# A change to a kernel

A Trainium2 kernel in raw Bass. Each change is traced through the code before it is run; then its result is given, and at the end why.

## The inputs

From the reference program:

~~~python
D_MODEL = 1024
BATCH = 1
SEQ = 512
DEPTH = 1
CONV_CH = D_MODEL // 2
CONV_WIDTH = 31
MLA_HEADS = 8
QK_NOPE = D_MODEL // 16
QK_ROPE = D_MODEL // 32
V_DIM = D_MODEL // 16
Q_LORA = 3 * D_MODEL // 8
KV_LORA = D_MODEL // 4
N_BRANCH = 2
IN_COLS = 2 * CONV_CH + Q_LORA + KV_LORA + QK_ROPE + N_BRANCH * D_MODEL
MEM_LEN = 256
X_HEADS = 4
X_HEAD_DIM = D_MODEL // 8
D_FF = 4 * D_MODEL
Q_BLOCK = 128
ROPE_THETA = 10000.0
EPS = 1e-6
CHUNK = 128
A_WIDTH = D_MODEL
A_GROUPS = 8
A_GROUP_DIM = A_WIDTH // A_GROUPS
N_HEADS = 16
HEAD_DIM = 64
B_WIDTH = N_HEADS * HEAD_DIM
DILATED_PATTERNS = ((128, 1), (512, 4), (2048, 16))
BLOCK = 128
N_BRANCHES = 2
NEG_INF = -1e30
IN_COLS_2 = 3 * A_WIDTH + 4 * B_WIDTH + N_BRANCHES * D_MODEL
_drawn_inputs = setup_inputs
def setup_inputs(seed=0):
    out = dict(first_inputs(seed))
    for name, value in second_inputs(seed + 1).items():
        if name != "x":
            out[name + "_2"] = value
    return out
def setup_inputs(seed=0):
    import zlib
    import numpy as np
    out = dict(_drawn_inputs(seed))
    spreads = {}
    factors = {'norm_mix_g': 6.6,
     'conv_b': 3.83,
     'conv_ln_g': 6.507,
     'conv_ln_b': 7.825,
     'q_norm_g': 8.0,
     'kv_norm_g': 8.0,
     'norm_xattn_g': 8.0,
     'norm_mem_g': 8.0,
     'norm_mlp_g': 8.065,
     'final_norm_g': 2.682,
     'b_s_2': 8.232,
     'g_v_2': 25.124}
    for name, (base, spread) in spreads.items():
        noise = np.random.default_rng([zlib.crc32(name.encode()), seed]).standard_normal(out[name].shape)
        drawn = base * np.exp(spread * noise) if base else spread * noise
        out[name] = __import__('jax').numpy.asarray(drawn.astype(out[name].dtype))
    for name, factor in factors.items():
        out[name] = (out[name] * factor).astype(out[name].dtype)
    return out
~~~

## The kernel

This version passes the check below. Parts that the changes do not touch are left out, as marked.

~~~python
from contextlib import ExitStack
import numpy as np
import concourse.bass as bass
from concourse import mybir
F32 = mybir.dt.float32
F32R = mybir.dt.float32r
I32 = mybir.dt.int32
ALU = mybir.AluOpType
ACT = mybir.ActivationFunctionType
AX_X = mybir.AxisListType.X
P = 128
S = 512
D = 1024
DT = D // P
QT = S // P
MEM = 256
CONV = 512
CT = CONV // P
TAPS = 31
PAD = TAPS - 1
HEADS = 8
NOPE, ROPE, VD = 64, 32, 64
# ... lines 23 to 25 left out
EPS = 1e-6
BIG = 1e30
PAIRS = 8
# ... lines 29 to 33 left out
VECS = [("norm_mix_g", 8), ("conv_b", 4), ("conv_ln_g", 4), ("conv_ln_b", 4), ("q_norm_g", 3), ("kv_norm_g", 2),
        ("norm_xattn_g", 8), ("norm_mem_g", 8), ("norm_mlp_g", 8), ("final_norm_g", 8), ("g_norm_2", 8),
        ("g_v_2", 8), ("g_final_2", 8)]
COL, NVEC = {}, 0
for _name, _n in VECS:
    COL[_name] = NVEC
# ... lines 40 to 54 stand in the diff
SQ0, SUMMED, _t, _s = {}, {}, 0, 0
for _name, _n in NORMS:
    SQ0[_name] = _t
    _t, _s = _t + _n, _s + (1 if _name in ADDED else _n)
    SUMMED[_name] = _s
# ... lines 60 to 78 left out
class Idx:
# ... lines 80 to 83 left out
    def times(self, m, k=0):
        v = self.static * m + k
        return v if self.i is None else v + (self.per * m) * self.i
    def v(self):
        return self.times(1)
# ... lines 89 to 91 left out
    def slot(self, m):
        assert self.per % m == 0
        return self.static % m
def build(nc, a, out):
    ctx = ExitStack()
    with ctx:
        def sem(name):
            return ctx.enter_context(nc.semaphore(name))
        def sb(name, shape, dt=F32, stack=ctx):
            return stack.enter_context(nc.sbuf_tensor(name, shape, dt))
        def bank(name):
            return ctx.enter_context(nc.psum_tensor(name, [P, 512], F32))
        lin = [bank("lin0"), bank("lin1")]
        sc = [bank("sc0"), bank("sc1"), bank("sc2")]
        tr = [bank("tr0"), bank("tr1")]
        ob = bank("ob")
        uh = sb("uh", [P, DT, S], F32R)
        ul = sb("ul", [P, DT, S], F32R)
# ... lines 110 to 114 left out
        conv = sb("conv", [P, CT + 1, S + PAD], stack=st)
# ... lines 116 to 121 left out
        st.enter_context(nc.sbuf_tensor("low_half", [P, 16 * S], F32))
# ... lines 123 to 142 left out
        vh = sb("vh", [P, DT, S], F32R, st)
        vl = sb("vl", [P, DT, S], F32R, st)
        av = sb("av", [P, PAIRS, S], stack=st)
# ... lines 146 to 149 left out
        wh = sb("wh", [P, 4, 1024], F32R)
        wl = sb("wl", [P, 4, 1024], F32R)
# ... lines 152 to 159 left out
        small = sb("small", [P, 80])
        logit = sb("logit", [P, 1280])
# ... lines 162 to 164 left out
        vtok = sb("vtok", [P, QT, P])
        ta, tb, tc, td, te = (sb(n, [P, S]) for n in ("ta", "tb", "tc", "td", "te"))
        bias = sb("bias", [P, S])
# ... lines 168 to 172 left out
        std, rstd = small[:, 4:8], small[:, 8:12]
# ... lines 174 to 184 left out
        pa = sb("pa", [P, 1280], stack=st)
        pb = sb("pb", [P, 384], stack=st)
# ... lines 187 to 197 left out
        ybh, ybl = uh, ul
# ... lines 199 to 201 left out
        atok = sb("atok", [P, QT, P])
        cq = gates[:, 11:16, :]
        acc, z = conv[:, 0:CT, 0:S], conv[:, 1:CT + 1, :]
        ws, bsb = ya[:, PAIRS - 1, 0:P], ya[:, PAIRS - 1, P:2 * P]
        mlp_scale = logit[:, 0:S]
# ... lines 207 to 212 stand in the diff
        sum_h, sum_x1, sum_gate, gate_sq = qt, kt, logit[:, S:2 * S], logit[:, 0:S]
        mem_landed, vecs_landed, taps_landed, consts_landed, pos_landed = (
            sem(n + "_landed") for n in ("mem", "vecs", "taps", "consts", "pos"))
        x_landed = [sem(f"x{q}_landed") for q in range(QT)]
        xsq_made, x_turned = sem("xsq_made"), sem("x_turned")
        x_std, x_rstd, xn_made = sem("x_std"), sem("x_rstd"), sem("xn_made")
        raw_landed = [sem("raw0_landed"), sem("raw1_landed")]
        swapped_landed, gating_landed = sem("swapped_landed"), sem("gating_landed")
        hi_made, lo_made = sem("hi_made"), sem("lo_made")
        chunk_entered = sem("chunk_entered")
# ... lines 223 to 230 left out
        std_made, rstd_made, diag_made, bc_ready = (sem(n) for n in ("std_made", "rstd_made", "diag_made", "bc_ready"))
        u_made, u_high, u_low = sem("u_made"), sem("u_high"), sem("u_low")
        kr_ready, kr_placed = sem("kr_ready"), sem("kr_placed")
        z_made, tap_done = sem("z_made"), sem("tap_done")
        vtr_ready, vtok_placed = sem("vtr_ready"), sem("vtok_placed")
        bias_made = sem("bias_made")
        second_scores_ready = sem("second_scores_ready")
        probs_scaled, turned_ready = sem("probs_scaled"), sem("turned_ready")
        turned_act, turned_dve = sem("turned_copied_scalar"), sem("turned_copied_vector")
# ... lines 240 to 243 left out
        m_made, m_high, m_low = sem("merged_made"), sem("merged_high"), sem("merged_low")
# ... lines 245 to 251 left out
        x1_made = sem("x1_made")
# ... lines 253 to 258 left out
        fin_scaled_vector, fin_scaled_scalar = sem("fin_scaled_vector"), sem("fin_scaled_scalar")
        sq_added, conv_added = sem("sq_added"), sem("conv_added")
        added_summed, gating_made = sem("added_summed"), sem("gating_made")
        gv_made, gvt_ready, atok_placed = sem("gv_made"), sem("gvt_ready"), sem("atok_placed")
        ws_masked, wst_ready, wst_placed = sem("ws_masked"), sem("wst_ready"), sem("wst_placed")
        mix_ready, mix_read, ya_made = sem("mix_ready"), sem("mix_read"), sem("ya_made")
# ... lines 265 to 271 stand in the diff
                eng.wait_ge(s, v)
        def now(eng, v):
            return v if isinstance(v, int) else eng.snap(eng.to_reg(v))
        def phase(name, per_c=0, per_j=0, i=None):
            return Idx(CHUNK0[name], per_c, i), Idx(JOB0[name], per_j, i)
        def col(name, k=0):
            return cols[:, COL[name] + k:COL[name] + k + 1]
        def evacuated(eng, j):
            eng.wait_ge(lin_freed[j.slot(2)], (j + 2).half())
# ... lines 281 to 288 left out
        BC_READ.update(conv=(y_norm, CT), mem=(mem_scaled, 1), mlp=(mlp_scaled, 1), second=(rbc_made, 1),
                       final=(x1_made, DT))
        NTOK = {"mem": MEM}
        WIDTH = {"q": QLORA, "kv": KVLORA, "conv": CONV}
# ... lines 293 to 298 left out
        SCORES_AT = [1, 1, 2, 3]
        FIRST, SECOND = [tr[0], tr[0], tr[1], ob], [sc[0], sc[0], sc[1], sc[2]]
        TURNED = ([(tr[0], 0), (tr[1], 0), (ob, 0), (tr[1], 384)], [(sc[0], 0), (sc[1], 0), (sc[2], 0), (sc[2], 256)])
        WEIGHTS = ([qt[:, 0:512], kt[:, 0:384], pts[:, 0:256], kt[:, 384:512]],
                   [pt[:, 0:512], pt[:, 512:896], pts[:, 256:512], pts[:, 512:640]])
        FIRST_WEIGHTS = ([pa[:, 0:512], pa[:, 512:896], pa[:, 896:1152], pa[:, 1152:1280]],
# ... lines 305 to 307 left out
        def _(sp):
            def view(w):
                return w.rearrange("(k p) m -> p k m", p=P)
            def place(c, k, m):
                at = now(sp, (c + -1).v())
                if not isinstance(at, int):
                    sp.wait_ge(lo_made, 1)
                wait(sp, lo_made, at)
                return raw[:, c.slot(2), 0:k * m].rearrange("p (k m) -> p k m", k=k)
            def load(c, w, first, k, m):
                src = view(w)[:, :, bass.ds(now(sp, first), m)]
                sp.dma_start(place(c, k, m), src).then_inc(raw_landed[c.slot(2)], 16)
            def load_rope(c, w, first, rope, k):
                half = ROPE // 2
                src, second, front = (view(w)[:, :, bass.ds(now(sp, at), n)] for at, n in
# ... lines 323 to 327 left out
            def stream(name, w, first, k, m):
                with sp.Fori(0, COUNTS[name][0] // 4) as i:
                    c, _ = phase(name, 4, 0, i)
                    for n in range(4):
                        load(c + n, w, first + m * n + (m * 4) * i, k, m)
# ... lines 333 to 337 left out
            c, _ = phase("latent")
# ... lines 339 to 347 left out
            with sp.Fori(0, 2) as i:
                c, _ = phase("conv", 4, 0, i)
                for m in range(4):
                    load(c + m, w_in, (m % 2) * CONV + (m // 2) * P + (2 * P) * i, DT, P)
            with sp.Fori(0, HEADS) as i:
                c, _ = phase("heads", 4, 0, i)
# ... lines 354 to 359 left out
            c, _ = phase("w_out")
            for m in range(DT):
                if m == 2:
                    sp.wait_ge(m_made, DT)
                    sp.dma_start(memtok[:], a["mem"][0].rearrange("(q p) n -> p q n", p=P)).then_inc(mem_landed, 16)
# ... lines 365 to 368 left out
            for half in range(2):
                stream(f"up{half}", a["w_mlp1"][0], half * FF // 2, DT, P)
                with sp.Fori(0, 4) as i:
                    c, _ = phase(f"down{half}", 4, 0, i)
# ... lines 373 to 376 left out
            with sp.Fori(0, PAIRS) as i:
                c, _ = phase("pairs", 8, 0, i)
                for m, first in enumerate((3, 4, 5, 0, 2, 6, 7, 8)):
                    load(c + m, w_in2, first * D + P * i, DT, P)
                    if m == 3:
                        weights, biases = a["w_s_2"][0][i], a["b_s_2"][0][i].partition_broadcast(P)
                        sp.wait_ge(mix_read, i + 1)
                        sp.dma_start(ws, weights).then_inc(gating_landed, 16)
# ... lines 385 to 395 stand in the diff
            step(pool.memset(ident[:], 0.0))
            pool.affine_select(out=ident[:], in_=ident[:], compare_op=ALU.not_equal, fill=1.0, base=0,
                               pattern=[[-1, P]], channel_multiplier=1).then_inc(pool_made, 1)
            step(pool.memset(bias[:], 0.0))
            pool.affine_select(out=bias[:], in_=bias[:], compare_op=ALU.is_ge, fill=BIG, base=S - P,
                               pattern=[[-1, S]], channel_multiplier=1).then_inc(pool_made, 1)
            def add_squares(name):
                n = NTOK.get(name, S)
                for f in range(1, NTILES[name]):
                    s_ = SQ0[name] + f
                    pool.wait_ge(sq_made, s_ + 1)
                    wait(pool, sq_added, ADD0[name] + f - 1)
                    total = TOTAL.get(name, sq_total)[:, 0:n]
                    pool.tensor_tensor(total, total, SLOTS.get(name, (ta, tb))[s_ % 2][:, 0:n], ALU.add)\
                        .then_inc(sq_added, 1)
            add_squares("q")
            add_squares("kv")
            pool.wait_ge(tap_done, 2 * (TAPS + 1))
            pool.tensor_tensor(conv_total[:], acc[:, 0, :], acc[:, 1, :], ALU.add).then_inc(conv_added, 1)
# ... lines 415 to 429 left out
            pool.wait_ge(std_made, NORM_NO["mlp"] + 1)
# ... lines 431 to 433 left out
            with pool.Fori(0, DT) as f:
                for n, (total, part) in enumerate(((sum_h, ta), (sum_x1, tb))):
                    pool.wait_ge(hsq_made, 2 * f + (n + 1))
                    pool.wait_ge(hsq_added, 2 * f + n + 1)
                    pool.tensor_tensor(total[:], total[:], part[:], ALU.add).then_inc(hsq_added, 1)
            pool.memset(sum_gate, 0.0).then_inc(sums_cleared, 1)
            pool.wait_ge(sums_cleared, 3)
            with pool.Fori(0, PAIRS) as f:
                pool.wait_ge(gsq_made, f + 1)
                pool.wait_ge(gsq_added, f + 1)
                pool.tensor_tensor(sum_gate, sum_gate, gate_sq, ALU.add).then_inc(gsq_added, 1)
            with pool.Fori(0, PAIRS) as i:
                at = now(pool, 32 * i + 32)
                pool.wait_ge(table_made, 1)
# ... lines 448 to 454 stand in the diff
                at = slice(k * w + m * P, k * w + (m + 1) * P)
                ins = pe.matmul(o, wh[:, slot, at], xh_, start=start, stop=False)
                if enter:
                    ins.then_inc(chunk_entered, 1)
                pe.matmul(o, wh[:, slot, at], xl_, start=False, stop=False)
                return pe.matmul(o, wl[:, slot, at], xh_, start=False, stop=stop)
            def open_job(j):
                wait(pe, lin_freed[j.slot(2)], j.half())
                return lin[j.slot(2)]
            def job(c, j, rows, xh_, xl_, n=S, before=None, between={}):
                o = open_job(j)[:, 0:n]
                wait(pe, lo_made, (c + 1).v())
                for k in range(rows):
                    if before is not None:
                        before(k)
                    if k in between:
                        between[k]()
                    ins = products(o, c.slot(4), k, 0, xh_[:, k, :], xl_[:, k, :], k == 0, k == rows - 1, P, k == 0)
                ins.then_inc(lin_ready, 1)
# ... lines 474 to 485 left out
            def tiles_of(sem_, base):
                return lambda k: pe.wait_ge(sem_, base + k + 1)
            def turn_tile(dst, src, n=QT, idt=ident):
                for q in range(n):
                    ins = pe.transpose(dst[:, q * P:(q + 1) * P], src(q), idt[:])
                return ins
            def sum_total(name):
                pe.wait_ge(std_made, NORM_NO[name])
                pe.wait_ge(sq_added, ADD0[name] + NTILES[name] - 1)
                for q in range(NTOK.get(name, S) // P):
                    ins = pe.matmul(tr[1][:, q:q + 1], TOTAL.get(name, sq_total)[:, q * P:(q + 1) * P], ones[:, 0:1],
                                    start=q == 0, stop=True, skip_group_check=True)
                ins.then_inc(sq_summed, 1)
            def broadcast(name):
                k = BC_NO[name]
                if k:
                    pe.wait_ge(*BC_READ[BROADCAST[k - 1]])
                pe.wait_ge(diag_made, k + 1)
                n = NTOK.get(name, S)
                pe.matmul(tr[0][:, 0:n], ones[:], te[:, 0:n], start=True, stop=True).then_inc(bc_ready, 1)
# ... lines 506 to 519 left out
            def scores_of_two(n0):
                wait(pe, logits_made, n0.times(4, 1))
                for q in range(QT):
                    for banks, rows, ready in ((FIRST, slice(0, 64), scores_ready),
# ... lines 524 to 527 left out
                        if q:
                            ins.then_inc(ready, 1)
            def turn_rows(n, banks, rows):
                for q in rows:
                    wait(pe, probs_scaled, n.times(4, q + 1))
                    for kb in range(q + 1):
                        b, o = banks[kb]
                        ins = pe.transpose(b[:, o + (q - kb) * P:o + (q - kb + 1) * P],
# ... lines 536 to 544 stand in the diff
                        ins = pe.matmul(ob[rows, kb * P:S], vtok[:, kb, rows], weights[p][kb], start=kb == 0,
                                        stop=kb == QT - 1)
                ins.then_inc(ob_ready, 1)
            pe.wait_ge(pool_made, 1)
            pe.wait_ge(vecs_landed, 16 * len(VECS))
            pe.transpose(tr[0][:, 0:NVEC], vrows[0:NVEC, :], ident[0:NVEC, 0:NVEC]).then_inc(vec_ready, 1)
            pe.wait_ge(start_made, 1)
            def turn_normed(f):
                if f >= 3:
                    pe.wait_ge(u_low, f - 2)
                turn_tile(sc[f % 3], lambda q: xn[:, q, f * P:(f + 1) * P]).then_inc(xt_ready, 1)
            def turn_bare(f):
                pe.wait_ge(*((u_low, DT) if f < 3 else (xt_copied, f - 2)))
                turn_tile(sc[f % 3], lambda q: xtok[:, q, f * P:(f + 1) * P]).then_inc(x_turned, 1)
            for q in range(QT):
                pe.wait_ge(x_landed[q], 16)
            pe.wait_ge(xn_made, QT)
# ... lines 562 to 564 left out
            for m in range(6):
                if m == 0:
                    job(c, j, DT, uh, ul, before=tiles_of(u_low, U0["mix"]),
                        between={k: lambda k=k: turn_normed(k + 2) for k in range(1, 6)})
# ... lines 569 to 589 left out
            for m in range(8):
                job(c + m, j + m, DT, uh, ul)
                if m == 0:
                    evacuated(pe, Idx(JOB0["latent"] + 5))
                    pe.wait_ge(start_made, SEL_MADE)
                    pe.matmul(sc[0][:], sel[64:128, :], logit[64:128, 0:S], start=True, stop=True).then_inc(kr_ready, 1)
                if m == 1:
                    broadcast("kv")
            pe.wait_ge(u_low, U0["kv"] + 2)
            pe.wait_ge(kr_placed, 1)
            def head(c, j, n, p):
                job(c, j, 3, cqh, cql)
                job(c + 1, j + 1, 2, ckh, ckl)
                def score():
                    freed_ = now(pe, (j + 3).half())
                    evacuated(pe, j)
# ... lines 606 to 612 stand in the diff
                        ins = pe.transpose(tr[0][:, kb * VD:(kb + 1) * VD], td[64:128, kb * P:(kb + 1) * P],
                                           ident[64:128, 64:128])
                    ins.then_inc(vtr_ready, 1)
                def turn_first():
                    wait(pe, vtok_placed, n.times(1, 1))
                    turn_rows(n, TURNED[1], (0, 1, 2))
                between = {1: turn_first, 3: lambda: turn_rows(n, TURNED[1], (3,))}
# ... lines 620 to 627 left out
            def sum_conv():
                pe.wait_ge(conv_added, CT - 1)
                pe.wait_ge(turned_act, HEADS)
                pe.matmul(sc[0][:], ones[:], conv_total[:], start=True, stop=True).then_inc(mean_ready, 1)
# ... lines 632 to 691 left out
            job(c, j, DT, xuh, xul, before=tiles_of(u_low, U0["xattn"]))
# ... lines 693 to 711 left out
                job(c + m, j + m, DT, uh, ul, before=tiles_of(u_low, U0["mlp"]) if m == 0 else None)
# ... lines 713 to 746 left out
            def pair(c, j, g, n0, n1):
                job(c + 2, j + 2, DT, vh, vl)
                def score():
# ... lines 750 to 752 left out
                    pe.wait_ge(std_made, NORM_NO["gate_v"] + 1)
                    scores_of_two(n0)
                def turn_values():
                    evacuated(pe, j + 2)
                    pe.wait_ge(logits_made, n0.times(4, 3))
                    turn_tile(tr[0], lambda q: td[:, q * P:(q + 1) * P]).then_inc(vtr_ready, 1)
                job(c + 3, j + 3, DT, vh, vl, between={2: score, 6: turn_values})
                def turn_first():
                    pe.wait_ge(vtok_placed, g.times(1, HEADS + 1))
                    turn_rows(n0, TURNED[0], (0, 1, 2))
# ... lines 763 to 769 stand in the diff
                    pe.wait_ge(turned_act, n0.times(1, 1))
                    pe.transpose(tr[0][:, 0:P], ws, ident[:]).then_inc(wst_ready, 1)
                job(c + 5, j + 5, DT, vh, vl, between={2: turn_gating, 6: turn_mixing})
                def mix():
                    pe.wait_ge(atok_placed, g.times(1, 1))
                    pe.wait_ge(wst_placed, g.times(1, 1))
                    for q in range(QT):
                        ins = pe.matmul(tr[1][:, q * P:(q + 1) * P], atok[:, q, :], wst[:], start=True, stop=True)
# ... lines 778 to 784 stand in the diff
            job(c, j, DT, vh, vl, before=tiles_of(u_low, U0["second"]))
            def sum_gating():
                pe.wait_ge(gsq_added, PAIRS + 1)
                sum_added(sum_gate)
            job(c + 1, j + 1, DT, vh, vl, between={6: sum_gating})
            with pe.Fori(0, PAIRS - 1) as i:
                c, j = phase("pairs", 8, 8, i)
                pair(c, j, Idx(0, 1, i), Idx(HEADS, 2, i), Idx(HEADS + 1, 2, i))
                job(c + 8, j + 8, DT, vh, vl)
                job(c + 9, j + 9, DT, vh, vl)
# ... lines 795 to 816 stand in the diff
                act.dma_start(xtok[:, q, :], a["x"][0][q * P:(q + 1) * P, :]).then_inc(x_landed[q], 16)
            def split(c):
                if c.i is None and c.static >= NCHUNKS:
                    return
                size = chunk_size(c.static)
                v = 16 * (c.static // 2 + 1)
                act.wait_ge(raw_landed[c.slot(2)], v if c.i is None else v + (8 * c.per) * c.i)
                if size == 3 * P or c.static == CHUNK0["latent"] + 5:
                    v = 32 if size != 3 * P else 64 + 8 * (c.static - CHUNK0["heads"])
                    act.wait_ge(swapped_landed, v if c.i is None else v + (8 * c.per) * c.i)
                wait(act, chunk_entered, (c + -2).v())
                act.activation(wh[:, c.slot(4), 0:size], raw[:, c.slot(2), 0:size], ACT.Copy).then_inc(hi_made, 1)
# ... lines 829 to 831 left out
            def to(j, dst, func, rows=slice(0, P), n=S, **kw):
                act.activation(dst, read(j)[rows, 0:n], func, **kw).then_inc(lin_freed[j.slot(2)], 1)
            def square(name, f, src):
                s, n = SQ0[name] + f, NTOK.get(name, S)
                dst = SLOTS.get(name, (ta, tb))[s % 2][:, 0:n]
                if f == 0:
                    dst = TOTAL.get(name, sq_total)[:, 0:n]
                elif f >= 3:
                    act.wait_ge(sq_added, ADD0[name] + f - 2)
                elif name == "kv":
                    act.wait_ge(sq_added, ADD0["kv"])
                act.activation(dst, src[:, 0:n], ACT.Square).then_inc(sq_made, 1)
            def norm_std(name):
                if NTILES[name]:
                    act.wait_ge(sq_summed, SUMMED[name])
                wait(act, rstd_made, NORM_NO[name])
                n = NTOK.get(name, S) // P
                act.activation(std[:, 0:n], tr[1][:, 0:n], ACT.Sqrt, bias=eps4 if name == "gate_v" else eps,
                               scale=1.0 / WIDTH.get(name, D)).then_inc(std_made, 1)
# ... lines 851 to 889 left out
            for m in range(6):
# ... lines 891 to 895 left out
                if m < 4:
                    for f in (2 * m, 2 * m + 1):
                        act.wait_ge(x_turned, f + 1)
                        act.activation(h[:, f, :], sc[f % 3][:], ACT.Copy).then_inc(xt_copied, 1)
# ... lines 900 to 906 left out
            for m in range(8):
# ... lines 908 to 910 left out
                else:
                    wait(act, z_made, m // 2 - 1)
                    to(j + m, (logit[:, 512:1024], pt[:, 0:512])[(m // 2) % 2], ACT.Tanh, scale=0.5)
                if m == 2:
                    norm_high("kv", ckh)
            def head(c, j, n, p, g):
# ... lines 917 to 942 stand in the diff
            g = HEADS // 2 - 1
            two_heads(c + 8 * g, j + 8 * g, Idx(2 * g), Idx(g), g)
            c, _ = phase("mla_out")
            for t in range(CT):
# ... lines 947 to 951 left out
            for t in range(CT + 1):
                if t < CT:
# ... lines 954 to 956 left out
                    act.activation((ta, tb)[t % 2][:], y, ACT.Tanh, bias=hb[:, t:t + 1], scale=0.5).then_inc(y_tanh, 1)
                if t:
                    act.wait_ge(y_made, t)
                    act.activation(yh[:, t - 1, :], (tc, td)[(t - 1) % 2][:], ACT.Copy).then_inc(y_high, 1)
                if t == 3:
                    split(c + 5)
            c, _ = phase("conv_out")
# ... lines 964 to 991 left out
            def x_exps(hd):
                for q in range(QT):
# ... lines 994 to 996 left out
                    act.activation(xp[:, hd % 2, q, :], b[:, (q % 2) * MEM:(q % 2 + 1) * MEM], ACT.Exp,
                                   bias=xnmax[:, k:k + 1], scale=minus_rstd[:, q:q + 1], accum_out=xden[:, k:k + 1]).then_inc(xp_made, 1)
# ... lines 999 to 1039 left out
            for half in range(2):
                with act.Fori(1 - half, 4) as i:
                    up(half, i)
                with act.Fori(0, 4) as i:
                    c, _ = phase(f"down{half}", 4, 2, i)
                    for m in range(2):
                        split(c + (2 * m + 2))
                        split(c + (2 * m + 3))
                        if half == 1:
# ... lines 1049 to 1053 left out
                            src = h[:, f.v(), :]
# ... lines 1055 to 1091 left out
            with act.Fori(0, PAIRS) as i:
                c, j = phase("pairs", 8, 8, i)
                g, n0, n1 = Idx(0, 1, i), Idx(HEADS, 2, i), Idx(HEADS + 1, 2, i)
# ... lines 1095 to 1109 left out
                act.activation(ta[:], read(j + 5)[:], ACT.Tanh, scale=0.5).then_inc(silu_tanh, 1)
                act.wait_ge(wst_ready, g.times(1, 1))
                act.activation(wst[:], tr[0][:, 0:P], ACT.Copy).then_inc(wst_placed, 1)
# ... lines 1113 to 1116 left out
                act.wait_ge(yb_made, g.times(1, 1))
                act.activation(ybh[:, g.v(), :], tc[:], ACT.Copy).then_inc(yb_high, 1)
# ... lines 1119 to 1121 left out
            act.wait_ge(lin_ready, JOB0["proj_b"])
            c, _ = phase("proj_b")
            for m in range(DT):
                if m:
                    split(c + (m + 2))
# ... lines 1127 to 1154 stand in the diff
            def lower(c):
                if c.i is None and c.static >= NCHUNKS:
                    return
                size = chunk_size(c.static)
                dve.wait_ge(hi_made, (c + 1).v())
                dve.tensor_tensor(wl[:, c.slot(4), 0:size], raw[:, c.slot(2), 0:size],
                                  wh[:, c.slot(4), 0:size].bitcast(F32), ALU.subtract).then_inc(lo_made, 1)
# ... lines 1162 to 1164 left out
            def freed(ins, j):
                ins.then_inc(lin_freed[j.slot(2)], 1)
# ... lines 1167 to 1169 left out
            def norm_rstd(name, dst=rstd):
                k, n = NORM_NO[name], NTOK.get(name, S) // P
                dve.wait_ge(std_made, k + 1)
                dve.reciprocal(dst[:, 0:n], std[:, 0:n]).then_inc(rstd_made, 1)
                dve.wait_ge(rstd_made, k + 1)
            def diagonal(name, r_, squared=False):
                for q in range(NTOK.get(name, S) // P):
                    at = r_[:, q:q + 1]
# ... lines 1178 to 1180 left out
            def norm_diag(name):
                norm_rstd(name)
                diagonal(name, rstd)
# ... lines 1184 to 1198 left out
            def maxima(n, ready=scores_ready, banks=SECOND, scored=None):
                for q in range(QT):
                    at = now(dve, (n if scored is None else scored).times(3, SCORES_AT[q]))
# ... lines 1202 to 1283 left out
            dve.tensor_copy(kt[64:128, :], sc[0][64:128, :]).then_inc(kr_placed, 1)
            norm_diag("kv")
            for m in range(1, 8):
# ... lines 1287 to 1291 left out
                if m % 2:
# ... lines 1293 to 1297 left out
                    dve.scalar_tensor_tensor(zt, th, 1.0, zt, ALU.add, ALU.mult).then_inc(z_made, 1)
            dve.wait_ge(z_made, CT)
            dve.wait_ge(pool_made, 2)
            def head(c, j, n, p, run):
                freed(dve.scalar_tensor_tensor(qt[:], read(j)[:], LINEAR_Q_SCALE, trig[:], ALU.mult, ALU.mult), j)
# ... lines 1303 to 1320 stand in the diff
                    zt, at = z[:, t, w % TAPS:w % TAPS + S], (acc[:, t, :], te[:])[w % 2]
                    k = (TAPS + 1) * t + w
                    tap_ = taps[:, bass.ds(TAPS * t + w % TAPS, 1)]
                    if w:
                        dve.wait_ge(tap_done, k - (1 < w < TAPS))
                    if w == 0:
                        ins = dve.tensor_scalar(at, zt, tap_, cols[:, bass.ds(COL["conv_b"] + t, 1)], ALU.mult, ALU.add)
                    elif w == 1:
                        ins = dve.tensor_scalar(at, zt, tap_, None, ALU.mult)
                    elif w < TAPS:
                        ins = dve.scalar_tensor_tensor(at, zt, tap_, at, ALU.mult, ALU.add)
# ... lines 1332 to 1338 stand in the diff
            lower(phase("heads")[0] + 2)
            with dve.Fori(0, CT - 1) as i:
                two_heads(*phase("heads", 8, 8, i), i, Idx(0, 2, i))
            c, j = phase("heads")
            two_heads(c + 8 * (CT - 1), j + 8 * (CT - 1), CT - 1, Idx(2 * (CT - 1)))
            c, j = phase("mla_out")
            def mla_out(f):
                g = gates[:, DT + f, :]
                freed(dve.scalar_tensor_tensor(g, g, 1.0, read(j + f)[:], ALU.add, ALU.mult), j + f)
            mla_out(0)
            dve.wait_ge(mean_ready, 1)
            dve.wait_ge(tap_done, CT * (TAPS + 1))
            for t in range(CT):
                dve.scalar_tensor_tensor(acc[:, t, :], sc[0][:], -1.0 / CONV, acc[:, t, :], ALU.mult, ALU.add)\
                    .then_inc(centred, 1)
# ... lines 1354 to 1362 stand in the diff
                dve.scalar_tensor_tensor(acc[:, t, :], acc[:, t, :], col("conv_ln_g", t), tr[0][:], ALU.mult, ALU.mult)\
                    .then_inc(y_norm, 1)
                if t % 2:
                    mla_out(4 + t // 2)
# ... lines 1367 to 1389 left out
            def add_to_h(f, j, scale=None):
                at = h[:, f, :]
                if scale is None:
                    freed(dve.tensor_tensor(at, read(j)[:], at, ALU.add), j)
                else:
                    freed(dve.scalar_tensor_tensor(at, read(j)[:], scale, at, ALU.mult, ALU.add), j)
# ... lines 1396 to 1604 left out
            with dve.Fori(0, PAIRS) as i:
                c, j = phase("pairs", 8, 8, i)
                g, n0, n1 = Idx(0, 1, i), Idx(HEADS, 2, i), Idx(HEADS + 1, 2, i)
# ... lines 1608 to 1647 left out
                dve.tensor_tensor(ya[:, i, :], ta[:], tb[:], ALU.mult).then_inc(ya_made, 1)
# ... lines 1649 to 1651 left out
            dve.wait_ge(yb_made, PAIRS)
            diagonal("final", final_rstd)
            c, j = phase("proj_b")
            for m in range(DT):
                if m:
                    lower(c + (m + 2))
                at = gb[:, m, :]
                freed(dve.scalar_tensor_tensor(at, at, 1.0, read(j + m)[:], ALU.add, ALU.mult), j + m)
                low(vl[:, m, :], ya[:, m, :], vh[:, m, :], ya_high, m + 1, ya_low)
                dve.wait_ge(bc_ready, BC_NO["final"] + 1)
                dve.scalar_tensor_tensor(h[:, m, :], h[:, m, :], col("final_norm_g", m), tr[0][:], ALU.mult,
                                         ALU.mult).then_inc(x1_made, 1)
            evacuated(dve, j + (DT - 1))
            c, j = phase("proj_a")
            for m in range(DT):
# ... lines 1667 to 1684 stand in the diff
        "w_proj_a_2", "w_proj_b_2", "w_out_2", "g_final_2"]
def shape_consts():
    c = np.zeros((P, NCONST), np.float32)
    half = ROPE // 2
# ... lines 1689 to 1707 left out
~~~

## The check

Each version is built for the chip and then run in the instruction-level simulator with its race detector on. The run must end, and the outputs must be finite and agree with the reference within bounds. A version can fail by a data race, a semaphore race, a deadlock, NaN or inf, wrong values, a read of memory that it has not written, or a refusal by the build. The simulator fills memory that was never written with NaN and refuses most reads of bytes that still belong to an earlier tile.

## Change 1, to the kernel above

~~~diff
--- before.py
+++ after.py
@@ -40,15 +40,15 @@
     NVEC += _n
 PHASES = [("latent", 6, 6), ("conv", 8, 8), ("heads", 32, 32), ("mla_out", 4, 8), ("conv_out", 4, 8),
           ("w_out", 8, 8), ("xkv", 8, 8), ("xq", 4, 4), ("xo", 4, 8), ("up0", 16, 16), ("down0", 16, 8), ("up1", 16, 16),
-          ("down1", 16, 8), ("av", 8, 8), ("pairs", 64, 64), ("proj_b", 8, 8), ("proj_a", 8, 8), ("w_out2", 8, 8)]
+          ("down1", 16, 8), ("av", 8, 8), ("pairs", 64, 64), ("proj_b", 8, 8), ("proj_a", 8, 8), ("w_out2", 8, 0)]
 CHUNK0, JOB0, NCHUNKS, NJOBS = {}, {}, 0, 0
 for _name, _c, _j in PHASES:
     CHUNK0[_name], JOB0[_name] = NCHUNKS, NJOBS
     NCHUNKS += _c
     NJOBS += _j
 NORMS = [("mix", 0), ("q", 3), ("kv", 2), ("conv", 4), ("mem", 8), ("xattn", 8), ("mlp", 8), ("second", 0),
-         ("final", 0), ("gate_v", 0), ("out", 8)]
-ADDED = ["q", "kv", "conv", "mem", "xattn", "mlp", "out"]
+         ("final", 0), ("gate_v", 0)]
+ADDED = ["q", "kv", "conv", "mem", "xattn", "mlp"]
 NORM_NO = {n: k for k, (n, _) in enumerate(NORMS)}
 BROADCAST = ["q", "kv", "conv", "mem", "mlp", "second", "final"]
 BC_NO = {n: k for k, n in enumerate(BROADCAST)}
@@ -207,6 +207,7 @@
         mem_scale = td[:, 0:MEM]
         fin = ya[:].rearrange("p f s -> p (f s)").rearrange("p (q n) -> p q n", q=QT)
         scaled = pt[:, 0:S]
+        out_gain, row_sq = logit[:, 0:D], small[:, 40:48]
         sq_total = logit[:, 0:S]
         TOTAL = {"q": pt[:, 0:S], "kv": vtok[:].rearrange("p q d -> p (q d)")}
         conv_total = ta
@@ -265,7 +266,10 @@
         silu_tanh, gate_prod = sem("silu_tanh"), sem("gate_prod")
         ob_ready, yb_made, yb_high, yb_low = (sem(n) for n in ("ob_ready", "yb_made", "yb_high", "yb_low"))
         ya_high, ya_low = sem("ya_high"), sem("ya_low")
-        fin_made, fin_ready, fin_copied, stored = (sem(n) for n in ("fin_made", "fin_ready", "fin_copied", "stored"))
+        fin_ready, fin_copied, stored = (sem(n) for n in ("fin_ready", "fin_copied", "stored"))
+        gain_landed, rows_ready, rows_added, row_squared, row_base, row_gained, row_std, row_rstd = (
+            sem(n) for n in ("gain_landed", "rows_ready", "rows_added", "row_squared", "row_base", "row_gained",
+                             "row_std", "row_rstd"))
         vector_steps, pool_steps = sem("vector_steps"), sem("pool_steps")
         def wait(eng, s, v):
             if not isinstance(v, int) or v > 0:
@@ -385,11 +389,19 @@
                         sp.dma_start(bsb, biases).then_inc(gating_landed, 16)
             stream("proj_b", a["w_proj_b_2"][0], 0, DT, P)
             stream("proj_a", a["w_proj_a_2"][0], 0, DT, P)
-            stream("w_out2", a["w_out_2"][0], 0, DT, P)
-            for q in (0, 2, 1, 3):
-                sp.wait_ge((fin_scaled_vector, fin_scaled_scalar)[q // 2], q % 2 + 1)
-                sp.dma_start(out[0][q * P:(q + 1) * P, :], fin[:, q, :]).then_inc(stored, 16)
-            sp.wait_ge(stored, 16 * QT)
+            sp.wait_ge(yb_made, PAIRS)
+            sp.dma_start(out_gain, a["g_final_2"].partition_broadcast(P)).then_inc(gain_landed, 16)
+            c, _ = phase("w_out2")
+            for m in range(8):
+                n, k = 512 * (m // 4), 2 * (m % 4)
+                src = view(a["w_out_2"][0])[:, k:k + 2, n:n + 512]
+                sp.dma_start(place(c + m, 2, 512), src).then_inc(raw_landed[(c + m).slot(2)], 16)
+            for q in range(QT):
+                for n in range(2):
+                    sp.wait_ge((fin_scaled_scalar, fin_scaled_vector)[n], q + 1)
+                    sp.dma_start(out[0][q * P:(q + 1) * P, 512 * n:512 * n + 512], fin[:, q, 512 * n:512 * n + 512])\
+                        .then_inc(stored, 16)
+            sp.wait_ge(stored, 16 * 2 * QT)
         @block.gpsimd
         def _(pool):
             step = chain(pool, pool_steps)
@@ -448,7 +460,6 @@
                 pool.wait_ge(gating_landed, at)
                 pool.affine_select(out=ws, in_=ws, compare_op=ALU.is_ge, fill=0.0, base=0, pattern=[[-1, P]],
                                    channel_multiplier=1).then_inc(ws_masked, 1)
-            add_squares("out")
         @block.tensor
         def _(pe):
             def products(o, slot, k, m, xh_, xl_, start, stop, w, enter):
@@ -536,9 +547,10 @@
                                            logit[:, LOFF[q] + kb * P:LOFF[q] + (kb + 1) * P], ident[:])
                 if QT - 1 in rows:
                     ins.then_inc(turned_ready, 1)
-            def weigh_both(n1, weights):
+            def weigh_both(n1, weights, placed=None):
                 wait(pe, turned_act, n1.times(1, 1))
-                wait(pe, turned_dve, n1.times(1, 1))
+                if placed is not None:
+                    wait(pe, turned_dve, placed)
                 for kb in range(QT):
                     for p in range(2):
                         rows = slice(64 * p, 64 * p + 64)
@@ -606,7 +618,6 @@
                     pe.wait_ge(lin_freed[(j + 1).slot(2)], freed_)
                     if p:
                         wait(pe, turned_act, n.times(1, 0))
-                        wait(pe, turned_dve, n.times(1, 0))
                     scores(n)
                 def turn_values():
                     for kb in range(QT):
@@ -763,7 +774,7 @@
                 job(c + 4, j + 4, DT, vh, vl, between={4: turn_first, 6: lambda: turn_rows(n0, TURNED[0], (3,))})
                 def turn_gating():
                     pe.wait_ge(gv_made, g.times(1, 1))
-                    pe.wait_ge(turned_dve, n0.times(1, 1))
+                    pe.wait_ge(turned_dve, g.times(2, 1))
                     turn_tile(tr[1], lambda q: tc[:, q * P:(q + 1) * P]).then_inc(gvt_ready, 1)
                 def turn_mixing():
                     pe.wait_ge(ws_masked, g.times(1, 1))
@@ -778,7 +789,7 @@
                     ins.then_inc(mix_ready, 1)
                 job(c + 6, j + 6, DT, vh, vl, between={
                     2: lambda: turn_rows(n1, TURNED[1], (0, 1, 2)), 4: lambda: turn_rows(n1, TURNED[1], (3,)), 6: mix})
-                job(c + 7, j + 7, DT, vh, vl, between={1: lambda: weigh_both(n1, WEIGHTS)})
+                job(c + 7, j + 7, DT, vh, vl, between={1: lambda: weigh_both(n1, WEIGHTS, g.times(2, 2))})
                 pe.wait_ge(mix_read, g.times(1, 2))
                 pe.wait_ge(yb_made, g.times(1, 1))
             c, j = phase("pairs")
@@ -795,22 +806,47 @@
             c, j = phase("pairs")
             g = PAIRS - 1
             pair(c + 8 * g, j + 8 * g, Idx(g), Idx(HEADS + 2 * g), Idx(HEADS + 1 + 2 * g))
-            def turn_output(f):
-                pe.wait_ge(fin_made, f + 1)
-                if f >= 3:
-                    pe.wait_ge(fin_copied, f - 2)
-                turn_tile(sc[f % 3], lambda q: (tc, td)[f % 2][:, q * P:(q + 1) * P]).then_inc(fin_ready, 1)
-            for name, hi, lo, ready, base in (("proj_b", ybh, ybl, yb_low, 1), ("proj_a", vh, vl, ya_low, 0),
-                                              ("w_out2", uh, ul, m_low, DT)):
-                c, j = phase(name)
-                for m in range(DT):
-                    job(c + m, j + m, DT, hi, lo, before=tiles_of(ready, base) if m == 0 else None)
-                    if name == "proj_b" and m == 0:
-                        broadcast("final")
-                    if name == "w_out2" and m:
-                        turn_output(m - 1)
-            turn_output(DT - 1)
-            sum_total("out")
+            def turn_residual(f):
+                pe.wait_ge(x1_made, DT)
+                if f >= 2:
+                    pe.wait_ge(fin_copied, f - 1)
+                turn_tile(tr[f % 2], lambda q: h[:, f, q * P:(q + 1) * P]).then_inc(fin_ready, 1)
+            c, j = phase("proj_b")
+            for m in range(DT):
+                job(c + m, j + m, DT, ybh, ybl, before=tiles_of(yb_low, 1) if m == 0 else None)
+                if m == 0:
+                    broadcast("final")
+            c, j = phase("proj_a")
+            for m in range(DT):
+                job(c + m, j + m, DT, vh, vl, before=tiles_of(ya_low, 0) if m == 0 else None)
+                turn_residual(m)
+            c, _ = phase("w_out2")
+            def token_rows(m, q):
+                bank = ((sc[0], sc[1], sc[2], ob), (lin[0], lin[1], tr[0], tr[1]))[m // 4][q]
+                slot, tok = (c + m).slot(4), slice(q * P, (q + 1) * P)
+                for k in range(2):
+                    f, at = 2 * (m % 4) + k, slice(512 * k, 512 * k + 512)
+                    if q == 0 and m < 4:
+                        pe.wait_ge(m_low, DT + f + 1)
+                    ins = pe.matmul(bank[:], uh[:, f, tok], wh[:, slot, at], start=f == 0, stop=False)
+                    if q == 0 and k == 0:
+                        ins.then_inc(chunk_entered, 1)
+                    pe.matmul(bank[:], ul[:, f, tok], wh[:, slot, at], start=False, stop=False)
+                    ins = pe.matmul(bank[:], uh[:, f, tok], wl[:, slot, at], start=False, stop=f == DT - 1)
+                if m % 4 == 3:
+                    ins.then_inc(rows_ready, 1)
+            for m in range(6):
+                pe.wait_ge(lo_made, (c + m + 1).v())
+                if m == 4:
+                    evacuated(pe, j + (DT - 2))
+                    evacuated(pe, j + (DT - 1))
+                    pe.wait_ge(fin_copied, DT)
+                for q in range(QT):
+                    token_rows(m, q)
+            for q in range(QT):
+                for m in (6, 7):
+                    pe.wait_ge(lo_made, (c + m + 1).v())
+                    token_rows(m, q)
         @block.scalar
         def _(act):
             for q in range(QT):
@@ -917,26 +953,29 @@
                 split(c + 3)
                 act.activation(kt[0:64, :], read(j + 1)[0:64, :], ACT.Copy)
                 to(j + 1, td[64:128, :], ACT.Copy, rows=slice(64, 128))
+                split(c + 4)
                 exps(n)
-                split(c + 4)
                 wait(act, rden_made, n.times(1, 1))
                 for q in range(QT):
                     at = logit[:, LOFF[q]:LOFF[q] + KEYS[q]]
                     act.activation(at, at, ACT.Copy, scale=rden[:, q:q + 1]).then_inc(probs_scaled, 1)
+                wait(act, vtr_ready, n.times(1, 1))
+                act.activation(vtok[:, :, VD * p:VD * p + VD], tr[0][:, 0:QT * VD].rearrange("p (q d) -> p q d", q=QT),
+                               ACT.Copy).then_inc(vtok_placed, 1)
                 to(j + 2, gates[:, g, :], ACT.Tanh, scale=0.5)
                 split(c + 5)
                 wait(act, turned_ready, n.times(1, 1))
                 act.activation(FIRST_WEIGHTS[p][0], sc[0][:], ACT.Copy)
-                act.activation(FIRST_WEIGHTS[p][1], sc[1][:, 0:384], ACT.Copy).then_inc(turned_act, 1)
-                split(c + 6)
-            split(phase("heads")[0] + 2)
-            act.wait_ge(z_made, CT)
+                act.activation(FIRST_WEIGHTS[p][1], sc[1][:, 0:384], ACT.Copy)
+                act.activation((pa[:, 896:1280], pb[:])[p], sc[2][:, 0:384], ACT.Copy).then_inc(turned_act, 1)
             def two_heads(c, j, n, f, at):
                 head(c, j, n, 0, 4 * at)
                 to(j + 3, gates[:, 4 * at + 1, :], ACT.Tanh, scale=0.5)
+                split(c + 6)
                 head(c + 4, j + 4, n + 1, 1, 4 * at + 2)
                 o_split(f, at)
                 to(j + 7, gates[:, 4 * at + 3, :], ACT.Tanh, scale=0.5)
+                split(c + 10)
             with act.Fori(0, HEADS // 2 - 1) as i:
                 two_heads(*phase("heads", 8, 8, i), Idx(0, 2, i), Idx(0, 1, i), i)
             c, j = phase("heads")
@@ -1127,28 +1166,35 @@
                 act.wait_ge(ya_made, m + 2)
                 act.activation(vh[:, m, :], ya[:, m, :], ACT.Copy).then_inc(ya_high, 1)
             c, _ = phase("proj_a")
+            act.wait_ge(ya_low, DT)
             for m in range(DT):
                 split(c + (m + 2))
                 act.wait_ge(m_made, DT + m + 1)
                 act.activation(uh[:, m, :], (tc, td)[m % 2][:], ACT.Copy).then_inc(m_high, 1)
-            def fin_copy(f):
-                act.wait_ge(fin_ready, f + 1)
-                act.activation(fin[:, :, f * P:(f + 1) * P], sc[f % 3][:].rearrange("p (q n) -> p q n", q=QT), ACT.Copy)\
+                act.wait_ge(fin_ready, m + 1)
+                act.activation(fin[:, :, m * P:(m + 1) * P], tr[m % 2][:].rearrange("p (q n) -> p q n", q=QT), ACT.Copy)\
                     .then_inc(fin_copied, 1)
             act.activation(small[:, 2:3], eps, ACT.Sqrt)
-            c, j = phase("w_out2")
-            for m in range(DT):
+            def row_squares(n, q):
+                act.wait_ge(rows_added, 4 * n + q + 1)
+                act.activation((ta, tb, tc, td)[q][:], fin[:, q, 512 * n:512 * n + 512], ACT.Square,
+                               accum_out=row_sq[:, 4 * n + q:4 * n + q + 1]).then_inc(row_squared, 1)
+            c, _ = phase("w_out2")
+            for m in range(8):
                 split(c + (m + 2))
-                evacuated(act, j + m)
-                square("out", m, h[:, m, :])
-                if m:
-                    fin_copy(m - 1)
-            norm_std("out")
-            fin_copy(DT - 1)
-            act.wait_ge(fin_copied, DT)
-            act.wait_ge(rstd_made, NORM_NO["out"] + 1)
-            for q in (2, 3):
-                act.activation(fin[:, q, :], fin[:, q, :], ACT.Copy, scale=rstd[:, q:q + 1]).then_inc(fin_scaled_scalar, 1)
+                if m == 4:
+                    for q in range(QT):
+                        row_squares(0, q)
+            act.wait_ge(row_base, 1)
+            for q in range(QT):
+                row_squares(1, q)
+                act.wait_ge(row_squared, QT + q + 1)
+                act.activation(std[:, q:q + 1], row_sq[:, QT + q:QT + q + 1], ACT.Sqrt, bias=row_sq[:, q:q + 1],
+                               scale=1.0 / D).then_inc(row_std, 1)
+                act.wait_ge(row_gained, q + 1)
+                act.wait_ge(row_rstd, q + 1)
+                act.activation(fin[:, q, 0:512], fin[:, q, 0:512], ACT.Copy, scale=rstd[:, q:q + 1])\
+                    .then_inc(fin_scaled_scalar, 1)
         @block.vector
         def _(dve):
             step = chain(dve, vector_steps)
@@ -1303,18 +1349,13 @@
                 lower(c + 3)
                 run(0)
                 maxima(n)
-                wait(dve, vtr_ready, n.times(1, 1))
-                dve.tensor_copy(vtok[:, :, VD * p:VD * p + VD],
-                                tr[0][:, 0:QT * VD].rearrange("p (q d) -> p q d", q=QT)).then_inc(vtok_placed, 1)
                 run(1)
                 wait(dve, probs_made, n.times(4, 4))
                 dve.reciprocal(rden, den).then_inc(rden_made, 1)
                 lower(c + 4)
+                run(2)
                 lower(c + 5)
-                run(2)
-                wait(dve, turned_ready, n.times(1, 1))
-                at = (pa[:, 896:1280], pb[:])[p]
-                dve.tensor_copy(at, sc[2][:, 0:384]).then_inc(turned_dve, 1)
+                run(3)
                 lower(c + 6)
             def two_heads(c, j, t, n):
                 def tap(w):
@@ -1332,7 +1373,7 @@
                     else:
                         ins = dve.tensor_tensor(acc[:, t, :], acc[:, t, :], te[:], ALU.add)
                     ins.then_inc(tap_done, 1)
-                for p, cuts in ((0, (0, 7, 10, 16)), (1, (16, 23, 26, TAPS + 1))):
+                for p, cuts in ((0, (0, 2, 4, 8, 16)), (1, (16, 18, 20, 24, TAPS + 1))):
                     head(c + 4 * p, j + 4 * p, n + p, p, lambda k: [tap(w) for w in range(cuts[k], cuts[k + 1])])
                 low(ol[:, t, :], ob[:], oh[:, t, :], o_high, (Idx(t) if isinstance(t, int) else Idx(0, 1, t)).times(1, 1),
                     o_low)
@@ -1354,9 +1395,9 @@
             mla_out(1)
             lower(c + 3)
             mla_out(2)
+            norm_diag("conv")
+            mla_out(3)
             lower(c + 4)
-            mla_out(3)
-            norm_diag("conv")
             dve.wait_ge(centred, CT)
             dve.wait_ge(bc_ready, BC_NO["conv"] + 1)
             for t in range(CT):
@@ -1667,18 +1708,34 @@
                 lower(c + (m + 2))
                 merge(m, j + m, av, gb, DT)
             merge_low(DT - 1, DT)
-            c, j = phase("w_out2")
-            dve.wait_ge(x1_made, DT)
-            for m in range(DT):
+            c, _ = phase("w_out2")
+            def add_rows(n, q):
+                bank = ((sc[0], sc[1], sc[2], ob), (lin[0], lin[1], tr[0], tr[1]))[n][q]
+                at = fin[:, q, 512 * n:512 * n + 512]
+                dve.wait_ge(fin_copied, DT)
+                dve.wait_ge(rows_ready, 4 * n + q + 1)
+                dve.scalar_tensor_tensor(at, bank[:], 0.5, at, ALU.mult, ALU.add).then_inc(rows_added, 1)
+            for m in range(8):
                 lower(c + (m + 2))
-                add_to_h(m, j + m, 0.5)
-                evacuated(dve, j + m)
-                wait(dve, fin_ready, m - 1)
-                dve.tensor_scalar((tc, td)[m % 2][:], h[:, m, :], col("g_final_2", m), None, ALU.mult).then_inc(fin_made, 1)
-            norm_rstd("out")
-            dve.wait_ge(fin_copied, DT)
-            for q in range(2):
-                dve.tensor_scalar(fin[:, q, :], fin[:, q, :], rstd[:, q:q + 1], None, ALU.mult).then_inc(fin_scaled_vector, 1)
+                if m == 3:
+                    for q in range(QT):
+                        add_rows(0, q)
+                if m == 5:
+                    dve.wait_ge(row_squared, QT)
+                    dve.tensor_scalar(row_sq[:, 0:QT], row_sq[:, 0:QT], 1.0 / D, EPS, ALU.mult, ALU.add)\
+                        .then_inc(row_base, 1)
+                    dve.wait_ge(gain_landed, 16)
+                    for q in range(QT):
+                        at = fin[:, q, 0:512]
+                        dve.tensor_tensor(at, at, out_gain[:, 0:512], ALU.mult).then_inc(row_gained, 1)
+            for q in range(QT):
+                add_rows(1, q)
+                dve.wait_ge(row_std, q + 1)
+                dve.reciprocal(rstd[:, q:q + 1], std[:, q:q + 1]).then_inc(row_rstd, 1)
+                dve.wait_ge(row_rstd, q + 1)
+                at = fin[:, q, 512:1024]
+                dve.scalar_tensor_tensor(at, at, rstd[:, q:q + 1], out_gain[:, 512:1024], ALU.mult, ALU.mult)\
+                    .then_inc(fin_scaled_vector, 1)
 USED = ["x", "mem", "positions", "norm_mix_g", "w_in", "conv_w", "conv_b", "conv_ln_g", "conv_ln_b", "w_conv_out",
         "q_norm_g", "w_uq", "kv_norm_g", "w_ukv", "w_mla_out", "w_out", "norm_xattn_g", "norm_mem_g", "w_xq", "w_xkv",
         "w_xo", "norm_mlp_g", "w_mlp1", "w_mlp2", "final_norm_g", "g_norm_2", "w_in_2", "w_s_2", "b_s_2", "g_v_2",
~~~

### Trace

1. The hunks in order:
   - Tables: `w_out2` keeps 8 chunks but has 0 jobs, and norm "out" is dropped.
   - Names: `out_gain` is `logit[:, 0:1024]` and `row_sq` is `small[:, 40:48]`. `fin_made` goes and eight semaphores come in.
   - SP: loads `out_gain`, loads `w_out2` as [2 x 512] chunks, and stores `out` in 8 pieces.
   - Pool: `add_squares("out")` is dropped.
   - PE: `turned_dve` waits become `placed`, `g.times(2, 1)` and `g.times(2, 2)`, and the one in `score` goes. `turn_residual` uses `tr`; `token_rows` uses `sc`, `ob`, `lin` and `tr`.
   - ACT heads: the `vtok` and `sc[2]` copies arrive, and the splits are rearranged.
   - ACT tail: `fin` copies, `row_squares`, square roots and scaling.
   - DVE heads: the two copies leave and there are four cuts. `norm_diag("conv")` moves up. The tail becomes `add_rows`, gain and scale.

2. `w_out2` loads. For m = 5, n = 512 and k = 2, so rows of tiles 2 and 3 and columns 512 to 1023 are loaded. In `token_rows`, f = 2*(5 % 4) + k gives 2 and 3, which matches. The chunk is 1024 columns, as before. Start falls at f = 0 (m = 0 and 4) and stop at f = 7 (m = 3 and 7), over a whole bank each time. `rows_ready` reaches 4 at m = 3 and 8 at m = 7, and `add_rows` waits for 4n + q + 1.

3. Are the banks free? `lin` is covered by `evacuated` on the last two proj_a jobs, and `tr` by `fin_copied` at DT. `sc` and `ob` come after `yb_made` in the last pair. `turn_residual(f)` waits for `fin_copied` at f - 1, which is the copy of f - 2 in the same `tr` bank, after `x1_made` at DT. These close.

4. `fin` is `ya`. ACT first writes it after `act.wait_ge(ya_low, DT)`, by which time DVE's reads of `ya` are complete. `add_rows` waits for `fin_copied` at DT. The first half goes `rows_added`, square, `row_squared` at 4, then gain, `row_gained`, `row_rstd` and scale, with a wait at each handover. The second half is read by Square before `row_std`, and DVE rewrites it after that wait. The variance is sum1/D + (sum0/D + EPS), which is right.

5. `out_gain` overwrites `logit` after `yb_made` at PAIRS, which follows the last transposes of the probabilities; DVE waits for `gain_landed`. Other users of `small[:, 40:48]` and the shape of `g_final_2` are in left-out lines.

6. `norm_diag("conv")` now precedes `mla_out(3)`. Whether PE sums conv before job 5 opens stands in left-out lines, so nothing is concluded.

7. DVE heads. The cuts (0,2,4,8,16) and (16,18,20,24,32) cover taps 0 to 31 once each, and runs 0 to 3 are all called. ACT's `vtok` copy waits for `vtr_ready`, and its `sc[2]` copy precedes the `turned_act` increment, which PE waits on. In pairs, `turned_dve` now counts from 0. The printed waits ask 2g+1 and 2g+2, consistent with two increments per pair.

8. Which chunks does ACT split in heads? Let H be `phase("heads")[0]`. Before, `split(H + 2)` ran once, then each head did c+3, c+4, c+5 and c+6: H+3 to H+6, then H+7 to H+10, and so on. Now a head does c+3, c+4 and c+5, and `two_heads` adds `split(c + 6)` and `split(c + 10)`. The first trip gives H+3, 4, 5, 6, 7, 8, 9 and 10, and the second begins at H+11. The removed lines include
   `split(phase("heads")[0] + 2)`
   and no added line calls it.

9. Might an unprinted line split H+2? Unprinted lines are unchanged, and `hi_made` counts one per chunk: `dve.wait_ge(hi_made, (c + 1).v())`. The passing code therefore split H+2 once, by the removed line. In the new `head` the hunk opens directly with `split(c + 3)`. The gap is real.

10. What does DVE do? `lower(phase("heads")[0] + 2)` is kept and waits for `hi_made >= H + 3`. After chunks 0 to H+1 the count is H+2. The next increment comes from `split(H + 3)`, which needs only its own `raw_landed` slot and `chunk_entered >= H + 1`. SP can load H+3 once `lo_made` is H+2, and PE enters chunk H with its lowered weights. So the wait is met by the wrong chunk.

11. `lower(H + 2)` then reads `raw[:, slot]` of H+2. Only `split(H + 2)` would have waited for `raw_landed` of that slot at that load's value. `split(H + 3)` waits on the other slot, and the wait of `split(H + 4)` on this slot comes later. Does issue order on SP help? The Trainium skill's DMA page says DMAs through one queue are not ordered in completion, and only the full semaphore count shows that the data has landed. So nothing here waits on the `raw_landed` value of H+2 itself before the DVE read. `wh` in that slot also still holds chunk H-2.

12. What follows: each `lower(c)` thereafter consumes the increment of `split(c + 1)`. For example, `lower(H + 3)` is met by `split(H + 4)`, whose load needs `lo_made` at H+3, already given. Execution can proceed past this place. The total of `hi_made` is NCHUNKS - 1, so the last `lower` would wait for ever. That hang stands far after this read.

13. Removing `act.wait_ge(z_made, CT)` leaves the ACT head writes near conv's tanh scratch. `exps` follows DVE's maxima, which come after DVE's own `z_made` wait. That part raises no printed conflict.

14. Weighing: the tail is well guarded, but the missing split of H+2 is certain on every schedule. The first thing met is DVE's read of `raw` with no wait on the load's landing, a data race; a hang at the last chunk ranks second and wrong weights third. The forecast is a failure by data race.

Verdict before the run: it fails with a data race (chance of passing: 4 in 100).

### Result

The version deadlocked.

~~~text
DeadlockException: Deadlock detected!
simulate(): machine quiescent with 17 timeline(s) still parked — deadlock:
  Core 0: DVE waits for ACT, ACT waits for DVE.
  The program has branches, so an instruction said to be still to come may never run.
  Core 0: DVE is stuck at I-7538 (TensorTensor, kernel.py:1206): hi_made (Sem118) is 48 and must be >= 49. ACT I-5540 (Activation, kernel.py:864) would add 1, but comes 6 i
~~~

## Why change 1 failed

Another version passed the same check. Against the failing version:

~~~diff
--- before.py
+++ after.py
@@ -976,6 +976,7 @@
                 o_split(f, at)
                 to(j + 7, gates[:, 4 * at + 3, :], ACT.Tanh, scale=0.5)
                 split(c + 10)
+            split(phase("heads")[0] + 2)
             with act.Fori(0, HEADS // 2 - 1) as i:
                 two_heads(*phase("heads", 8, 8, i), Idx(0, 2, i), Idx(0, 1, i), i)
             c, j = phase("heads")
~~~

The change removes `split(phase("heads")[0] + 2)` but keeps `lower(phase("heads")[0] + 2)`. From PHASES, "heads" starts at chunk 6 + 8 = 14, so chunk 16 is never split. Each split adds one to `hi_made`, and `lower` waits with `dve.wait_ge(hi_made, (c + 1).v())`. From chunk 16 on, `lower(c)` therefore needs the increment of `split(c + 1)`.

That holds while ACT can run one split ahead. In the last head c is 14 + 28 = 42, so `lower(c + 6)` is chunk 48 and needs 49. ACT's last split in `two_heads` is `split(c + 10)`, with c = 38, also chunk 48. Chunks 0 to 48 without 16 give 48, the value in the message. The 49th increment is due from the next split, likely chunk 49, which the message puts a few instructions further on. ACT stops before it on something DVE does after this `lower`; the line is not printed. The cycle closes.

Hunk 1 restores the call, and with it the missing increment, the `raw_landed` wait and the write of `wh`. It cures the fault. The rule is the count in the code. A chip would hang as well, since the semaphore can never reach its value (not run).

The trace in hindsight. Steps 8 to 10 found the missing split and its shift correctly. In step 12, "Execution can proceed past this place" was true of `lower(H + 3)`, and the hang did come far after the read of `raw`, at chunk 48. The step went wrong in putting the hang at the last `lower`, as if every boundary before it could be passed. It tried the shift only at `lower(H + 3)`. Since each `lower(c)` needed `split(c + 1)`, every boundary where ACT's next split might wait for DVE had to be tested. The end of the last `two_heads` was the place: `split(c + 10)` and the last head's `lower(c + 6)` are both chunk 48, one increment short.

Step 14 then ranked a race above a hang that step 12 had itself shown to be certain. That the read of `raw` in step 11 has no wait on its own load's count follows from the code. The message reports no race. The passing version does not have that gap, because the restored split waits on `raw_landed`.

To carry over. When a change moves calls that each add one to a counting semaphore, list the chunk numbers on both sides. For a missing one, follow the shift to each place where the producer's next increment may wait for the consumer, since the hang can come there and not at the final count.
